# A change to a kernel

A Trainium2 kernel in raw Bass. Each change is traced through the code before it is run; then its result is given, and at the end why.

## The inputs

From the reference program:

~~~python
D_MODEL = 1024
BATCH = 1
SEQ = 512
DEPTH = 1
HEAD_DIM = 64
ATTN_HEADS = 8
ATTN_WIDTH = ATTN_HEADS * HEAD_DIM
ROPE_DIM = HEAD_DIM // 4
ROPE_THETA = 500000.0
DILATED_PATTERNS = ((128, 1), (512, 4), (2048, 16))
HG_HEADS = 4
HG_EXPAND = 128
HG_VDIM = 128
HG_KDIM = HG_HEADS * HG_EXPAND
HG_WIDTH = HG_HEADS * HG_VDIM
HG_CHUNK = 64
MIX_WIDTH = ATTN_WIDTH + HG_WIDTH
IN_SIZES = (ATTN_WIDTH, ATTN_WIDTH, ATTN_WIDTH, HG_KDIM, HG_KDIM, HG_WIDTH, HG_WIDTH)
IN_COLS = sum(IN_SIZES)
D_FF = 2816
EPS = 1e-6
NEG_INF = -1e30
DEPTH_2 = 2
N_HEADS = 8
N_KV = 2
HPG = N_HEADS // N_KV
ATTN_W = N_HEADS * HEAD_DIM
KV_W = N_KV * HEAD_DIM
CONV_CH = D_MODEL - ATTN_W
CONV_W = 3
D_MIX = ATTN_W + CONV_CH
CMP_BLOCK = 32
CMP_STRIDE = 16
CMP_HIDDEN = 256
SEL_BLOCK = 64
SEL_TOPN = 16
WINDOW = 512
WIN_QBLOCK = 128
SEL_QCHUNK = 64
N_EXPERTS = 8
TOP_K = 2
D_FF_EXPERT = 1408
N_DENSE = (DEPTH_2 + 1) // 2
N_MOE = DEPTH_2 // 2
ALPHA = (2 * DEPTH_2) ** 0.25
LN_EPS = 1e-5
def setup_inputs(seed=0):
    out = dict(first_inputs(seed))
    for name, value in second_inputs(seed + 1).items():
        if name != "x":
            out[name + "_2"] = value
    return out
def setup_inputs(seed=0):
    import zlib
    import numpy as np
    out = dict(_drawn_inputs(seed))
    spreads = {}
    factors = {'ffn1_norm': 3.188,
     'q_norm': 8.0,
     'k_norm': 8.0,
     'hg_out_norm': 4.497,
     'ffn2_norm': 5.525,
     'cmp_pos_2': 5.023,
     'cmp_b1_2': 8.0,
     'cmp_b2_2': 8.0}
    for name, (base, spread) in spreads.items():
        noise = np.random.default_rng([zlib.crc32(name.encode()), seed]).standard_normal(out[name].shape)
        drawn = base * np.exp(spread * noise) if base else spread * noise
        out[name] = jnp.asarray(drawn.astype(out[name].dtype))
    for name, factor in factors.items():
        out[name] = (out[name] * factor).astype(out[name].dtype)
    return out
~~~

## The kernel

This version passes the check below. Parts that the changes do not touch are left out, as marked.

~~~python
from contextlib import ExitStack
import numpy as np
import concourse.bass as bass
from concourse import mybir
F32 = mybir.dt.float32
F32R = mybir.dt.float32r
I32 = mybir.dt.int32
U32 = mybir.dt.uint32
ALU = mybir.AluOpType
ACT = mybir.ActivationFunctionType
AX = mybir.AxisListType
P = 128
S = 512
NT = S // P
D = 1024
KD = D // P
FF = 2816 // P
FF_PARTS = (12, 10)
HD = 64
HEADS = 8
SCALE = float(HD) ** -0.5
EPS = 1e-6
# ... lines 23 to 28 stand in the diff
ALPHA = 4.0 ** 0.25
NE = 8
FE = 1408 // P
CAP = 160
# ... lines 33 to 35 left out
EXTRA = (2 * S - NE) // CAP
PLAN = 16
NPAD = NCMP + 1
# ... lines 39 to 41 left out
DEALT = (20,) + (7,) * 8 + (8,) * 16 + (9,) * 4
WIN = 4 * NCMP
TILE = P * P // P
UPS = 12
# ... lines 46 to 52 stand in the diff
NCONST = 6 * P
def vector_columns():
    at, col = 0, {}
    names = [("ffn1_norm", 8), ("mix_norm", 8), ("ffn2_norm", 8), ("q_norm", 1), ("k_norm", 1),
# ... lines 57 to 65 left out
def stream_plan():
# ... lines 67 to 71 left out
        for part, n in enumerate(FF_PARTS):
# ... lines 73 to 82 left out
    for l in (1, 2):
        stage(f"in{l}", [ITEM] * 4)
        stage(f"tok{l}", [KD * 280])
# ... lines 86 to 91 left out
def build(nc, t, out):
    sizes, first = stream_plan()
    with ExitStack() as ctx:
        def sb(name, shape, dt=F32, on=ctx):
            return on.enter_context(nc.sbuf_tensor(name, shape, dt))
        def sem(name):
            return ctx.enter_context(nc.semaphore(name))
# ... lines 99 to 167 left out
        with ExitStack() as moe:
# ... lines 169 to 171 left out
            xtok = sb("xtok", [P, NT, D], on=moe)
            raw_m = sb("raw_m", [P, RAWS, 2 * D], on=moe)
            wmh = sb("wmh", [P, SPLITS, 2 * D], F32R, on=moe)
            wml = sb("wml", [P, SPLITS, 2 * D], F32R, on=moe)
            lastrow = sb("lastrow", [P, 2 * D], on=moe)
            xrow = sb("xrow", [P, D], on=moe)
            xrow_t = sb("xrow_t", [TAIL, D], on=moe)
# ... lines 179 to 185 left out
            y_rows = sb("y_rows", [P, D], on=moe)
            y_tail = sb("y_tail", [P, 256], on=moe)
# ... lines 188 to 200 left out
            nxt = sb("nxt", [P, 3, 2], on=moe)
            cur = sb("cur", [P, 2], on=moe)
            over = sb("over", [1, 4, (BLOCKS - 1) * NE], on=moe)
            match = sb("match", [1, 2, EXTRA, (BLOCKS - 1) * NE], on=moe)
# ... lines 205 to 210 stand in the diff
        def vec(name):
            at, n = VCOL[name]
            return vecs[:, at:at + n]
        raw_loaded = [sem("raw_loaded0"), sem("raw_loaded1")]
        hi_ready, lo_ready, item_done, evac_done = (sem(n) for n in ("hi_ready", "lo_ready", "item_done", "evac_done"))
        consts_loaded, vecs_loaded, stored = sem("consts_loaded"), sem("vecs_loaded"), sem("stored")
        x_loaded = [sem(f"x_loaded{i}") for i in range(KD)]
        raw_first, hi_first, lo_first = sem("raw_first"), sem("hi_first"), sem("lo_first")
        r_sq, r_sum, r_stat, r_rstd, r_turned, u_ready = (sem(n) for n in (
            "r_sq", "r_sum", "r_stat", "r_rstd", "r_turned", "u_ready"))
        silu_ready, gated_ready, hidden_hi, hidden_lo = (sem(n) for n in ("silu_ready", "gated_ready", "hidden_hi", "hidden_lo"))
        x_hi, x_lo = sem("x_hi"), sem("x_lo")
        act_chain, dve_chain = sem("act_chain"), sem("dve_chain")
        n_sum, n_sq, n_stat, n_rstd, n_out, n_mean, n_ctr, n_bias = (sem(n) for n in (
# ... lines 225 to 233 left out
        splits = ["ffn1", "mix", "mixed0", "ffn2", "ln_in", "mixed1", "ln1_0", "ln2_0", "mixed2", "tok"]
# ... lines 235 to 253 left out
        b_scores, b_max, b_exp, b_probs, b_turned, b_copied, b_pv = (sem(n) for n in (
            "b_scores", "b_max", "b_exp", "b_probs", "b_turned", "b_copied", "b_pv"))
        q_sq, q_stat, q_rstd, q_normed, q_turned, q_done = (sem(n) for n in (
            "q_sq", "q_stat", "q_rstd", "q_normed", "q_turned", "q_done"))
        tables1 = sem("tables1")
        g_act, g_dve = sem("g_act"), sem("g_dve")
        h_att, h_masked, h_turned, h_ktok, h_upd, h_state, h_out, h_sq, h_stat, h_rstd, h_rec = (sem(n) for n in (
# ... lines 261 to 268 left out
        x_free, qk_hi, qk_lo, p_half, p_evac, h_hi, h_lo = (sem(n) for n in (
# ... lines 270 to 273 left out
        def flat(ap):
            return ap.rearrange("p a s -> p (a s)")
# ... lines 276 to 283 left out
        def pe_block1_mixer(pe):
# ... lines 285 to 312 left out
            def updates(h):
# ... lines 314 to 316 left out
                for c in range(NCHUNK - 1):
                    rows = slice((c % 2) * CHUNK, (c % 2) * CHUNK + CHUNK)
# ... lines 319 to 342 left out
            def dense_tok(n, tt, i):
                k = (i + 4) % KD
                cols, tok = slice(k * 256, (k + 1) * 256), slice(tt * P, (tt + 1) * P)
# ... lines 346 to 385 left out
            def scores(s):
# ... lines 387 to 391 left out
                for product in range(3):
                    for g in range(2):
                        rows, at, q, k = spread(c, g, i)
# ... lines 395 to 475 left out
        def act_gates(act, step):
            if step == 0:
# ... lines 478 to 480 left out
                nc.scalar.activation(flat(hf), flat(hf), ACT.Sigmoid).then_inc(g_act, 1)
                act.preload_act_table_set(LN_EXP)
            if step == 1:
                act.wait_ge(g_dve, 3)
                nc.scalar.activation(flat(hf), flat(hf), ACT.Ln).then_inc(g_act, 1)
# ... lines 486 to 493 left out
            if step == 4:
                act.wait_ge(evac_done, first["inh"] + 6)
                nc.scalar.activation(flat(hg), flat(hg), ACT.Silu).then_inc(g_act, 1)
                act.preload_act_table_set(LN_EXP)
        def dve_gates(dve, chain, step):
            if step == 0:
# ... lines 500 to 502 left out
                nc.vector.tensor_tensor(lbv[:, 2], lb[:, 4:8], lbv[:, 0], ALU.subtract).then_inc(g_dve, 1)
# ... lines 504 to 524 left out
            if step == 2:
# ... lines 526 to 529 left out
                nc.vector.tensor_tensor(to, gc[:, :, :, CHUNK - 1:CHUNK].to_broadcast([P, 2, 2 * NCHUNK, CHUNK]), gc,
                                        ALU.subtract).then_inc(g_dve, 1)
# ... lines 532 to 535 left out
        def act_block1_mixer(act, chain):
# ... lines 537 to 549 left out
            def keys(h):
# ... lines 551 to 553 left out
                nc.scalar.copy(flat(ktok), ps[:, 3]).then_inc(h_ktok, 1)
# ... lines 555 to 568 left out
            def hold(c):
# ... lines 570 to 576 left out
                nc.scalar.copy(flat(xh[:, held(c)]), flat(pqk[:, 2 * c:2 * c + 2])).then_inc(qk_hi, 1)
# ... lines 578 to 628 left out
        def dve_block1_mixer(dve, chain):
# ... lines 630 to 667 left out
            def finish(h):
# ... lines 669 to 675 left out
                nc.vector.tensor_tensor(recurrent(wl, h), hn[:, 2], recurrent(wh, h).bitcast(F32), ALU.subtract).then_inc(h_lo, 1)
            def hold(c):
                dve.wait_ge(qk_hi, c + 1)
                nc.vector.tensor_tensor(flat(xl[:, held(c)]), flat(pqk[:, 2 * c:2 * c + 2]), flat(xh[:, held(c)]).bitcast(F32),
                                        ALU.subtract).then_inc(qk_lo, 1)
# ... lines 681 to 724 left out
            def out_lo(c):
                dve.wait_ge(x_hi, MIX0 + c + 1)
                nc.vector.tensor_tensor(xl[:, c], ps[:, 6 + c % 2], xh[:, c].bitcast(F32), ALU.subtract).then_inc(x_lo, 1)
# ... lines 728 to 744 left out
        q_hi, d_window, d_hi, d_lo = (sem(n) for n in ("q_hi", "d_window", "d_hi", "d_lo"))
        d_hidden, d_gelu, d_small, d_keys, d_chain = (sem(n) for n in ("d_hidden", "d_gelu", "d_small", "d_keys", "d_chain"))
        c_scores, c_shifted, c_exp, c_probs, c_turned, c_copied = (sem(n) for n in (
            "c_scores", "c_shifted", "c_exp", "c_probs", "c_turned", "c_copied"))
        v_half, v_u, v_gated, v_conv, gates_ready, tables2 = (sem(n) for n in (
            "v_half", "v_u", "v_gated", "v_conv", "gates_ready", "tables2"))
        o_done, o_hi, o_lo = sem("o_done"), sem("o_hi"), sem("o_lo")
# ... lines 752 to 768 left out
        def pe_mixer(pe, l, mixed_early):
# ... lines 770 to 818 left out
            for i in range(NT):
                for c in range(4):
                    for part, src in enumerate((qh, ql)):
                        for g in range(2):
                            rows, at = slice(g * HD, g * HD + HD), (i % 2) * 256 + c * 2 * NPAD
# ... lines 824 to 826 left out
            def scores(s):
# ... lines 828 to 833 left out
                for product in range(3):
                    for g in range(2):
                        rows = slice(g * HD, g * HD + HD)
# ... lines 837 to 894 left out
        def act_mixer(act, chain, l):
# ... lines 896 to 898 left out
            for j in range(4):
# ... lines 900 to 908 left out
                else:
                    act.wait_ge(item_done, n + 1)
                    dst = qh[:, 2 * j - 2:2 * j] if j < 3 else kh[:]
                    nc.scalar.copy(flat(dst), flat(ps[:, in_bank(l + 1, j):in_bank(l + 1, j) + 2])).then_inc(q_hi, 1)
# ... lines 913 to 984 left out
        def dve_mixer(dve, chain, l):
# ... lines 986 to 989 left out
            for j in range(4):
# ... lines 991 to 996 left out
                if j == 0:
# ... lines 998 to 1000 left out
                    for kv in range(2):
# ... lines 1002 to 1004 left out
                        for g in range(2):
                            src = ps[g * HD:(g + 1) * HD, in_bank(l + 1, 0) + kv].rearrange("p (m c r) -> p c m r", c=8, r=2)
                            for par in range(2):
                                rows = slice(par * HD, par * HD + HD)
# ... lines 1009 to 1017 left out
                        if kv:
                            dve.sem_inc(evac_done, 1)
                        hi, lo = windows(kv)[:, :, 0], windows(kv)[:, :, 1]
                        nc.vector.tensor_tensor(lo, wnf.rearrange("p c g n -> p c (g n)"), hi.bitcast(F32),
                                                ALU.subtract).then_inc(d_lo, 1)
                else:
                    hi, lo = (qh[:, 2 * j - 2:2 * j], ql[:, 2 * j - 2:2 * j]) if j < 3 else (kh[:], kl[:])
                    dve.wait_ge(q_hi, 3 * l + j)
                    nc.vector.tensor_tensor(flat(lo), flat(ps[:, in_bank(l + 1, j):in_bank(l + 1, j) + 2]), flat(hi).bitcast(F32),
                                            ALU.subtract).then_inc(evac_done, 1)
# ... lines 1028 to 1033 left out
            for j in range(4):
# ... lines 1035 to 1037 left out
                if j % 2 == 0:
                    dve.sem_inc(evac_done, 1)
# ... lines 1040 to 1049 left out
                dve.sem_inc(d_hidden, 1)
# ... lines 1051 to 1068 left out
            def conv_out(q):
# ... lines 1070 to 1077 left out
                dve.sem_inc(v_conv, 1)
            half_split(nb + 1, 0)
            dve.wait_ge(d_small, l + 1)
            for g in range(2):
                rows = slice(g * HD, g * HD + HD)
# ... lines 1083 to 1090 left out
            nc.vector.tensor_tensor(kcs[:, NPAD:2 * NPAD], kcf[:], kcs[:, 0:NPAD].bitcast(F32), ALU.subtract).then_inc(d_keys, 1)
# ... lines 1092 to 1094 left out
            for g in range(2):
# ... lines 1096 to 1105 left out
                nc.vector.tensor_tensor(rows16, rows16, cst[:, g, 0].unsqueeze(2).to_broadcast([P, 16, NPAD]),
                                        ALU.subtract).then_inc(c_shifted, 1)
# ... lines 1108 to 1141 left out
            def out_lo(t):
# ... lines 1143 to 1145 left out
                nc.vector.tensor_tensor(ql[:, :, cols], ps[:, 6 + t % 2].rearrange("p (c q) -> p c q", c=4),
                                        qh[:, :, cols].bitcast(F32), ALU.subtract).then_inc(o_lo, 1)
            for s in range(STEPS + 4):
# ... lines 1149 to 1170 left out
                for c in range(4):
                    if s == chunk_end(8 + c) + 3:
                        dve.wait_ge(x_hi, base + c + 1)
                        nc.vector.tensor_tensor(conv_part(wl, c), cy[:, c], conv_part(wh, c).bitcast(F32), ALU.subtract).then_inc(x_lo, 1)
        def cs_flat(g):
            return cs[:, g].rearrange("p i c n -> p (i c n)")
        m_turned, m_rows, m_logits, m_logits_out, m_folded, m_pair, m_pair_exp, m_picked, m_ranks, m_list = (sem(n) for n in (
            "m_turned", "m_rows", "m_logits", "m_logits_out", "m_folded", "m_pair", "m_pair_exp", "m_picked", "m_ranks", "m_list"))
        tables3, rows_stored = sem("tables3"), sem("rows_stored")
        e_raw = [sem(f"e_raw{i}") for i in range(RAWS)]
        e_hi, e_lo, e_done, e_pick, e_index, e_gidx, e_gather, e_xturn, e_xhi, e_xlo, e_xtail = (sem(n) for n in (
            "e_hi", "e_lo", "e_done", "e_pick", "e_index", "e_gidx", "e_gather", "e_xturn", "e_xhi", "e_xlo", "e_xtail"))
# ... lines 1183 to 1191 stand in the diff
        for name, width in MTAB:
            tab[name] = mtab[:, at:at + width]
            at += width
        iota, upper, ones, iota8, fold = (tab[n] for n in ("iota", "upper", "ones", "iota8", "fold"))
        router = tab["router"].rearrange("p (k e) -> p k e", e=32)
        rows_dram = nc.dram_tensor("token_rows", [S, D], F32, kind="Internal").ap()
        y_dram = nc.dram_tensor("expert_rows", [2 * S + CAP + 8, D], F32, kind="Internal").ap()
        y_quarters = y_dram.rearrange("r (g c) -> (r g) c", g=4)
# ... lines 1200 to 1203 left out
        def moe_size(n):
            n %= NI
            return 8 * up_size(n // 2) if n < UPS else D * min(2, FE - 2 * (n - UPS))
        def sp_moe(sp):
            def load(expert, n):
                src = t["moe"][bass.ds(expert * NI + n, 1) if not isinstance(expert, int) else slice(expert * NI + n, expert * NI + n + 1)]
                sp.dma_start(raw_m[:, n % RAWS, 0:moe_size(n)],
                             src.rearrange("o p c -> (o p) c")[:, 0:moe_size(n)]).then_inc(e_raw[n % RAWS], 16)
            sp.wait_ge(evac_done, len(sizes))
            for n in range(RAWS):
                load(0, n)
            sp.dma_start(lastrow[:], t["lastrow"].to_broadcast([P, 2 * D])).then_inc(lastrow_loaded, 16)
            for tt in range(NT):
                sp.wait_ge(m_rows, 2 * tt + 2)
                sp.dma_start(rows_dram[tt * P:(tt + 1) * P], xtok[:, tt]).then_inc(rows_stored, 16)
# ... lines 1219 to 1224 stand in the diff
                expert = sp.value_load(plan[0:1, 1, bass.ds(q + 1, 1)], min_val=0, max_val=NE - 1)
# ... lines 1226 to 1240 stand in the diff
            sp.wait_ge(stored, 16 * NT)
        def pool_moe(pool):
            def gather():
# ... lines 1244 to 1259 stand in the diff
                pool.sem_inc(e_ready, 1)
                pool.indirect_dma_start(y_dram, bass.IndirectOffsetOnAxis(ap=sidx[:, 0:1], axis=0), y_rows[:], None).then_inc(e_scatter, 16)
# ... lines 1262 to 1267 stand in the diff
                g = k % 4
                pe.wait_ge(n_bias, KD * LN["ln1_1"] + k + 1)
                mm = nc.tensor.matmul(ps[32 * g:32 * g + 32, 4], router[:, k], xT[:, k], start=(k < 4), stop=(k >= 4))
            mm.then_inc(m_logits, 1)
            def turn_rows(b):
# ... lines 1273 to 1275 left out
                for kk in range(4):
                    mm = nc.tensor.transpose(ps[:, b % 4, kk * P:(kk + 1) * P], xT[:, 4 * kh + kk, tt * P:(tt + 1) * P], ident)
# ... lines 1278 to 1301 left out
            def turn_x(p, part):
                pe.wait_ge(e_gather, p * 32 + 32)
                for k in range(4):
                    mm = nc.tensor.transpose(ps[:, part, k * P:(k + 1) * P],
                                             xrow[:, (4 * part + k) * P:(4 * part + k + 1) * P], ident)
                if part:
                    for k in range(KD):
                        mm = nc.tensor.transpose(ps[:, 2, k * TAIL:(k + 1) * TAIL], xrow_t[:, k * P:(k + 1) * P],
                                                 ident[0:TAIL, 0:TAIL])
                mm.then_inc(e_xturn, 1)
            index(0)
            turn_x(0, 0)
# ... lines 1314 to 1320 stand in the diff
                    grp, half = n // 2, n % 2
                    w, j = up_size(grp), grp // 2
                    if n == 0:
                        pe.wait_ge(e_xtail, p + 1)
                    loaded(n)
                    if half == 0 and grp >= 2:
                        pe.wait_ge(e_glu, p * 6 + (grp - 1))
                    if n == 2:
                        pe.wait_ge(e_y_act, p + 1)
                    for k in range(4):
                        both = raw_m[:, n % RAWS, 2 * w * k:2 * w * (k + 1)].rearrange("p (b c) -> p b c", b=2)
                        for g in range(ways(j)):
                            mm = nc.tensor.matmul(ps[32 * g:32 * g + 32, 2 + grp % 2, 0:P], xg_tail[:, 4 * half + k],
                                                  both[:, :, HD * g:HD * (g + 1)], start=(half == 0 and k == 0),
                                                  stop=(half == 1 and k == 3))
                    return mm
                def up_full(n):
                    grp, half = n // 2, n % 2
# ... lines 1339 to 1341 left out
                    pe.wait_ge(e_lo, p * NI + (n + 1))
                    for k in range(4):
                        kk = 4 * half + k
                        cols = slice(2 * w * k, 2 * w * (k + 1))
                        dst = ps[:, grp % 2, 0:2 * w]
                        nc.tensor.matmul(dst, xg_hi[:, kk], wmh[:, n % SPLITS, cols], start=(kk == 0), stop=False)
                        nc.tensor.matmul(dst, xg_hi[:, kk], wml[:, n % SPLITS, cols], start=False, stop=False)
                        mm = nc.tensor.matmul(dst, xg_lo[:, kk], wmh[:, n % SPLITS, cols], start=False, stop=(kk == KD - 1))
# ... lines 1350 to 1356 stand in the diff
                    rows = 32 * ways(j)
                    nc.tensor.transpose(ps[:, 5, 0:rows], hm_tail[0:rows, j], ident[0:rows, 0:rows]).then_inc(e_turn, 1)
                def chunks_of(n):
                    return range(2 * (n - UPS), min(2 * (n - UPS) + 2, FE))
                def down_tail(n):
# ... lines 1362 to 1365 left out
                    for c in chunks_of(n):
                        for g in range(4):
                            at = (c - chunks_of(n)[0]) * D + g * 256
                            mm = nc.tensor.matmul(ps[32 * g:32 * g + 32, 3, 0:256],
                                                  gg_tail[:, c // 4, TAIL * (c % 4):TAIL * (c % 4 + 1)],
                                                  raw_m[:, n % RAWS, at:at + 256], start=(c == 0), stop=(c == FE - 1))
                    return mm
                def down_full(n):
                    pe.wait_ge(e_glo, p * 3 + (chunks_of(n)[0] // 4 + 2))
                    pe.wait_ge(e_lo, p * NI + (n + 1))
                    for c in chunks_of(n):
                        for half in range(2):
                            at = (c - chunks_of(n)[0]) * D + half * S
                            cols = slice(at, at + S)
                            dst = ps[:, 6 + half]
# ... lines 1381 to 1384 left out
                for n in range(0, UPS, 4):
# ... lines 1386 to 1388 left out
                        turn_hidden(n // 4 - 1)
                    up_tail(n).then_inc(e_done, 1)
                    up_tail(n + 1).then_inc(e_done, 1)
                    up_tail(n + 2)
# ... lines 1393 to 1415 stand in the diff
                act.wait_ge(m_turned, b + 1)
                nc.scalar.copy(xtok[:, tt, kh * S:(kh + 1) * S], ps[:, b % 4]).then_inc(m_rows, 1)
            act.wait_ge(m_pair, 1)
            nc.scalar.activation(pair[:, 0], pair[:, 0], ACT.Exp).then_inc(m_pair_exp, 1)
            def split(p, n, ahead=0):
                act.wait_ge(e_raw[n % RAWS], ((p + ahead) * (NI // RAWS) + (n // RAWS + 1)) * 16)
                if not (isinstance(p, int) and n < SPLITS):
                    act.wait_ge(e_done, (p + ahead) * NI + (n - SPLITS + 1))
                cols = slice(0, moe_size(n))
                nc.scalar.copy(wmh[:, n % SPLITS, cols], raw_m[:, n % RAWS, cols]).then_inc(e_hi, 1)
# ... lines 1426 to 1431 left out
            split(0, 0)
            split(0, 1)
            act.sem_inc(e_y_act, 1)
            x_hi_part(0, 0)
# ... lines 1436 to 1442 stand in the diff
                    nc.scalar.activation(sil[:, grp % 2, 0:w], ps[:, grp % 2, 0:w], ACT.Silu)
                    nc.scalar.activation(sil_tail[0:rows, grp % 2], ps[0:rows, 2 + grp % 2, 0:HD],
                                         ACT.Silu).then_inc(e_silu, 1)
                def hidden(j):
# ... lines 1447 to 1449 left out
                    nc.scalar.copy(gg_tail[:, j, 0:32 * n], ps[:, 5, 0:32 * n]).then_inc(e_gtail, 1)
                for n in range(NI):
                    if n % 2 == 0 and 2 <= n <= UPS:
# ... lines 1453 to 1470 stand in the diff
                chain.then(nc.scalar.activation(mv[:, tt, 2:3], mv[:, tt, 1:2], ACT.Ln, bias=LN_EPS))
                nc.scalar.activation(mv[:, tt, 3:4], mv[:, tt, 2:3], ACT.Exp, scale=-0.5).then_inc(f_rstd, 1)
        def dve_moe(dve, chain):
# ... lines 1474 to 1476 left out
            nc.vector.tensor_copy(pcol[:, :, 1], tab["ids"])
# ... lines 1478 to 1488 left out
            nc.vector.tensor_tensor(pair[:, 0], top[:, :, 1], top[:, :, 0], ALU.subtract).then_inc(m_pair, 1)
# ... lines 1490 to 1492 left out
            nc.vector.tensor_tensor(is1, iota_b, at[:, :, 0:1].to_broadcast(wide), ALU.is_equal)
            chain.then(nc.vector.tensor_tensor(is2, iota_b, at[:, :, 1:2].to_broadcast(wide), ALU.is_equal))
# ... lines 1495 to 1500 left out
            nc.vector.scalar_tensor_tensor(by_token, is2, float(S), tab["ids"].unsqueeze(2).to_broadcast(wide), ALU.mult, ALU.add)
# ... lines 1502 to 1519 left out
            def indices(p):
                dve.wait_ge(e_index, p + 1)
                found = ps[:, 5, P:P + 8].rearrange("p (b c) -> p b c", b=2)
                nc.vector.tensor_copy(gidx[:], found[:, :, 1]).then_inc(e_gidx, 1)
                nc.vector.tensor_copy(nxt[:, 0], found[:, :, 0])
                nc.vector.tensor_tensor(nxt[:, 1], found[:, :, 3], tab["empty"], ALU.mult).then_inc(e_empty, 1)
                dve.wait_ge(e_empty, p + 1)
                nc.vector.tensor_tensor(nxt[:, 1], nxt[:, 1], found[:, :, 2], ALU.add).then_inc(e_next, 1)
# ... lines 1528 to 1539 left out
            wide = [1, EXTRA, more]
            turn = iota[0:1, 1:1 + EXTRA].unsqueeze(2).to_broadcast(wide)
            chain.then(nc.vector.tensor_tensor(match[:, 0], over[:, 2:3].to_broadcast(wide), turn, ALU.is_equal))
            for rowno, value in ((0, iota[0:1, NE:NE + more]), (1, over[:, 3])):
                chain.then(nc.vector.tensor_tensor(match[:, 1], match[:, 0], value.unsqueeze(1).to_broadcast(wide), ALU.mult))
                chain.then(nc.vector.tensor_reduce(plan_f[:, rowno, NE:NE + EXTRA], match[:, 1], AX.X, ALU.add))
            chain.then(nc.vector.tensor_scalar(plan_f[:, 0, NP_AT:NP_AT + 1], over[:, 1, more - 1:more], float(NE), None, ALU.add))
            chain.then(nc.vector.tensor_scalar(plan_f[:, 1, NP_AT:NP_AT + 1], plan_f[:, 0, NP_AT:NP_AT + 1], -1.0, None, ALU.add))
            nc.vector.tensor_copy(plan[:], plan_f[:]).then_inc(m_list, 1)
            def split(p, n, ahead=0):
                dve.wait_ge(e_hi, (p + ahead) * NI + (n + 1))
                cols = slice(0, moe_size(n))
                nc.vector.tensor_tensor(wml[:, n % SPLITS, cols], raw_m[:, n % RAWS, cols], wmh[:, n % SPLITS, cols].bitcast(F32),
                                        ALU.subtract).then_inc(e_lo, 1)
            def x_lo_part(p, part):
                dve.wait_ge(e_xhi, p * 2 + (part + 1))
                cols = slice(4 * part, 4 * part + 4)
                nc.vector.tensor_tensor(xg_lo[:, cols].rearrange("p k c -> p (k c)"), ps[:, part],
                                        xg_hi[:, cols].rearrange("p k c -> p (k c)").bitcast(F32), ALU.subtract).then_inc(e_xlo, 1)
            split(0, 0)
            split(0, 1)
            dve.sem_inc(e_stored, 1)
            dve.sem_inc(e_glo, 1)
            x_lo_part(0, 0)
# ... lines 1564 to 1570 stand in the diff
                    dve.wait_ge(e_silu, p * 6 + (grp + 1))
                    nc.vector.tensor_tensor(hm[:, 4 * j:4 * j + ng, HD * b:HD * (b + 1)],
                                            sil[:, b, 0:w].rearrange("p (g c) -> p g c", g=ng),
                                            ps[:, b, w:2 * w].rearrange("p (g c) -> p g c", g=ng), ALU.mult)
                    nc.vector.tensor_tensor(hm_tail[0:32 * ng, j, HD * b:HD * (b + 1)], sil_tail[0:32 * ng, b],
                                            ps[0:32 * ng, 2 + b, HD:P], ALU.mult).then_inc(e_glu, 1)
                def hidden(j):
                    dve.wait_ge(e_ghi, p * 3 + (j + 1))
                    n = ways(j)
# ... lines 1580 to 1585 stand in the diff
                    nc.vector.tensor_copy(cur[:], nxt[:, 0])
# ... lines 1587 to 1630 stand in the diff
                    finish(tt - 1)
            finish(NT - 1)
        @block.sync
        def _(sp):
            for part in range(2):
                sp.dma_start(by_part(raw[:, 0, 0:ITEM], part), by_part(t["ffn1_up"][0], part)).then_inc(
                    raw_loaded[0] if part else raw_first, 16)
            def load_items(n0, count, size, source):
                def step(n, slot, half, j):
                    if not (isinstance(n, int) and n < 2):
                        sp.wait_ge(lo_ready, n - 1)
                    at = source[j] if isinstance(j, int) else source[bass.ds(j, 1)].rearrange("o p c -> (o p) c")
                    if not (isinstance(n, int) and n == 0):
                        sp.dma_start(raw[:, slot, 0:size], at).then_inc(raw_loaded[slot], 16)
                item_loop(sp, n0, count, step)
# ... lines 1646 to 1659 left out
            for l in range(2):
                load_items(first[f"in{l + 1}"], 4, ITEM, t[f"in{l + 1}"][0:4])
                load_items(first[f"tok{l + 1}"], 1, KD * 280, t[f"tok{l + 1}"])
# ... lines 1663 to 1668 left out
        def act_split(n, slot, half, size):
            nc.scalar.wait_ge(raw_loaded[slot], (half + 1) * 16)
# ... lines 1671 to 1673 left out
        def dve_split(n, slot, half, size):
            nc.vector.wait_ge(hi_ready, n + 1)
            nc.vector.tensor_tensor(wl[:, slot, 0:size], raw[:, slot, 0:size], wh[:, slot, 0:size].bitcast(F32),
                                    ALU.subtract).then_inc(lo_ready, 1)
# ... lines 1678 to 1686 left out
            def then(self, ins):
                self.n += 1
                ins.then_inc(self.s, 1)
                self.eng.wait_ge(self.s, self.n)
# ... lines 1691 to 1748 left out
        def _(act):
# ... lines 1750 to 1767 left out
            def norm_stats(name, n):
# ... lines 1769 to 1777 left out
                nc.scalar.activation(mean_square, ps[:, 3], ACT.Square, scale=float(KD) ** 0.5).then_inc(n_sq, 1)
# ... lines 1779 to 1883 left out
        def _(dve):
            chain = Chain(dve, dve_chain)
            def rms_lo(name, c, i=None):
                dve.wait_ge(x_hi, split_base[name] + (c if i is None else i) + 1)
                nc.vector.scalar_tensor_tensor(xl[:, c], xT[:, c], vec(RMS_GAIN[name])[:, c:c + 1], xh[:, c].bitcast(F32),
                                               ALU.mult, ALU.subtract).then_inc(x_lo, 1)
# ... lines 1890 to 1896 left out
            def norm(name, n):
# ... lines 1898 to 1901 left out
                for k in range(KD):
                    nc.vector.tensor_tensor(xT[:, k], xT[:, k], ps[:, 3], ALU.subtract).then_inc(n_ctr, 1)
                dve.wait_ge(n_ctr, 2 * KD * (i + 1))
                dve.wait_ge(n_rstd, i + 1)
                def low(k):
                    dve.wait_ge(x_hi, split_base[name] + k + 1)
                    nc.vector.scalar_tensor_tensor(xl[:, k], xT[:, k], vec(b)[:, k:k + 1], xh[:, k].bitcast(F32), ALU.add,
                                                   ALU.subtract).then_inc(x_lo, 1)
# ... lines 1910 to 1917 left out
            def ffn(name, ups, old, new, after=None, norm_name=None):
                for part, count in enumerate(FF_PARTS):
                    n0 = first[f"{name}_up{part}"]
                    u0 = ups + (FF_PARTS[0] if part else 0)
                    def up(n, slot, half, j):
# ... lines 1923 to 1946 left out
                        nc.vector.tensor_tensor(lo, gated[:, slot], hi.bitcast(F32),
                                                ALU.subtract).then_inc(hidden_lo, 1)
# ... lines 1949 to 1991 left out
            for part in range(2):
                for c in range(4 * part, 4 * part + 4):
                    rms_lo("ffn1", c)
                    if c % 4 == 0:
                        dve.wait_ge(hi_ready if part else hi_first, 1)
                        nc.vector.tensor_tensor(by_part(wl[:, 0, 0:ITEM], part), by_part(raw[:, 0, 0:ITEM], part),
                                                by_part(wh[:, 0, 0:ITEM].bitcast(F32), part), ALU.subtract).then_inc(
# ... lines 1999 to 2039 left out
        def _(pe):
# ... lines 2041 to 2071 left out
            def columns(stage, count, chunks, hi_x, lo_x, ready, base, order=None, rms=None, norm=None):
                order = order or range(chunks)
                def step(n, slot, half, j):
# ... lines 2075 to 2085 left out
                    last = isinstance(j, int) and j == count - 1
# ... lines 2087 to 2149 left out
            def tokens(n, width):
                slot = n % 2
                wait_item(n)
                for tt in range(NT):
# ... lines 2154 to 2157 left out
                    tok = slice(tt * P, (tt + 1) * P)
# ... lines 2159 to 2201 left out
def expert_layout(wg, wu, wd):
# ... lines 2203 to 2211 left out
    rows = wd[:, np.array(order).reshape(-1)].reshape(NE, FE, P, D)
# ... lines 2213 to 2215 left out
def shape_constants():
# ... lines 2217 to 2223 left out
    half = HD // 8
# ... lines 2225 to 2245 left out
    tok = np.arange(NT)[None, :, None] * P + p[:, :, None]
# ... lines 2247 to 2250 left out
def lay_out(i):
# ... lines 2252 to 2284 left out
    for l in range(2):
# ... lines 2286 to 2292 left out
        pairs = np.arange(HEADS * HD).reshape(2, 4, HD).transpose(1, 0, 2).reshape(-1)
        u, bg, cg = (w[:, 1304 + 512 * n:1816 + 512 * n] for n in range(3))
        ucg = np.concatenate([u.reshape(D, 4, 1, P), cg.reshape(D, 4, 1, P)], axis=2).reshape(D, D)
        t[f"in{l + 1}"] = column_layout(np.concatenate([kc, vc, w[:, pairs], ks, kw, ucg, bg], axis=1))
        t[f"tok{l + 1}"] = token_layout(np.concatenate([vs, vw, w[:, 1280:1304]], axis=1), 280)
        t[f"cmp{l + 1}"] = np.ascontiguousarray(
            i["cmp_w1_2"][l].reshape(4, 8, P, 256).transpose(0, 2, 1, 3)).reshape(4, P, ITEM)
        w_o = i["w_o_2"][l]
        t[f"out{l + 1}"] = column_layout(np.concatenate([w_o[pairs], w_o[512:]], axis=0))
        small = np.zeros((P, 480), np.float32)
        w2 = i["cmp_w2_2"][l].reshape(2, 2, P, HD).transpose(0, 2, 1, 3)
        small[:, 0:256] = np.concatenate([w2[0], w2[0]], axis=2).reshape(P, 256)
        small[:, 256:384] = w2[1].reshape(P, P)
        small[:, 384:448] = i["cmp_b2_2"][l, 1][None, :]
        small[:, 448:480] = i["cmp_pos_2"][l].reshape(2, 16, P).transpose(2, 0, 1).reshape(P, 32)
# ... lines 2308 to 2311 left out
    q, tok = np.arange(P), np.arange(P)[:, None] + P * np.arange(NT)[None, :]
    empty = np.stack([2 * S + q, 2 * S + P + q % 32], axis=1)
    stretch = np.stack([q * 0 + 1, q * 0 + 4], axis=1)
    router = np.zeros((P, KD, 32), np.float32)
    router[:, :, 0:NE] = i["moe_router_2"][0].reshape(KD, P, NE).transpose(1, 0, 2)
# ... lines 2317 to 2323 stand in the diff
    return t
def kernel(**inputs):
    import concourse.bacc as bacc
    from concourse.bass_utils import run_bass_kernel_spmd
# ... lines 2328 to 2330 left out
    shape = (S, D)
# ... lines 2332 to 2334 left out
    return got.reshape(1, S, D)
~~~

## The check

Each version is built for the chip and then run in the instruction-level simulator with its race detector on. The run must end, and the outputs must be finite and agree with the reference within bounds. A version can fail by a data race, a semaphore race, a deadlock, NaN or inf, wrong values, a read of memory that it has not written, or a refusal by the build. The simulator fills memory that was never written with NaN and refuses most reads of bytes that still belong to an earlier tile.

## Change 1, to the kernel above

~~~diff
--- before.py
+++ after.py
@@ -23,6 +23,7 @@
 LN_EPS = 1e-5
 NEG = -1e30
 LN_EXP = "natural_log_exp_and_others"
+SILU = "silu_and_others"
 CHUNK = 64
 NCHUNK = S // CHUNK
 NCMP = S // 16 - 1
@@ -46,7 +47,8 @@
 NI = UPS + 6
 RAWS, SPLITS = 6, 3
 MTAB = (("iota", WIDE), ("upper", P), ("ones", P), ("iota8", NE), ("fold", NE), ("ids", NT), ("empty", 2), ("stretch", 2),
-        ("shift", 2), ("router", KD * 32))
+        ("shift", 2), ("router", KD * 32),
+        ("tokens", S))
 SLOT = 24 * TILE
 ITEM = 16 * TILE
 IDENT, ONES_D, ONES_H, ROT, HMASK, LESS_D = (P * i for i in range(6))
@@ -205,6 +207,9 @@
             plan_f = sb("plan_f", [1, 2, PLAN], on=moe)
             plan = sb("plan", [1, 2, PLAN], I32, on=moe)
             bn = sb("bn", [P, NT, 2, 6], on=moe)
+            yin = sb("yin", [P, 2, 2, D], on=moe)
+            onehot = sb("onehot", [P, 2, S], on=moe)
+            at_row = sb("at_row", [P, 3, 2], on=moe)
             mv = sb("mv", [P, NT, 4], on=moe)
         ps = ctx.enter_context(nc.psum_tensor("ps", [P, 8, S], F32))
         ident = consts[:, IDENT:IDENT + P]
@@ -1183,9 +1188,11 @@
         e_silu, e_glu, e_turn, e_ghi, e_gtail, e_glo, e_next, e_sidx, e_y_act, e_y_dve, e_scatter, e_stored = (sem(n) for n in (
             "e_silu", "e_glu", "e_turn", "e_ghi", "e_gtail", "e_glo", "e_next", "e_sidx", "e_y_act", "e_y_dve", "e_scatter", "e_stored"))
         e_cols, e_empty, e_wide, e_ready = sem("e_cols"), sem("e_empty"), sem("e_wide"), sem("e_ready")
-        lastrow_loaded = sem("lastrow_loaded")
-        y_loaded = [sem(f"y_loaded{i}") for i in range(NT)]
-        f_stat, f_rstd, f_row = sem("f_stat"), sem("f_rstd"), sem("f_row")
+        lastrow_loaded, e_row = sem("lastrow_loaded"), sem("e_row")
+        y_loaded = sem("y_loaded")
+        AT_BANK = (0, 4, 2, 6)
+        f_sum, f_stat, f_rstd, f_row = sem("f_sum"), sem("f_stat"), sem("f_rstd"), sem("f_row")
+        y_cleared, y_added, f_part = sem("y_cleared"), sem("y_added"), sem("f_part")
         NP_AT = PLAN - 1
         at = 0
         tab = {}
@@ -1219,6 +1226,11 @@
             for n in range(RAWS, NI):
                 sp.wait_ge(e_done, n - RAWS + 1)
                 load(0, n)
+                if n == RAWS:
+                    sp.wait_ge(y_added, 1)
+                if n < RAWS + 2 * NT:
+                    for part in (n - RAWS,):
+                        sp.dma_start(y_dram[part * P:(part + 1) * P], yin[:, 0, 0]).then_inc(y_cleared, 16)
             sp.wait_ge(m_list, 1)
             passes = sp.value_load(plan[0:1, 0, NP_AT:NP_AT + 1], min_val=NE, max_val=NE + EXTRA)
             with sp.Fori(0, passes - 1) as q:
@@ -1226,15 +1238,6 @@
                 for n in range(NI):
                     sp.wait_ge(e_done, q * NI + (NI + n - RAWS + 1))
                     load(expert, n)
-            last = sp.value_load(plan[0:1, 1, NP_AT:NP_AT + 1], min_val=NE - 1, max_val=NE + EXTRA - 1)
-            for n in range(2):
-                sp.wait_ge(e_done, last * NI + (NI + n - RAWS + 1))
-                sp.sem_inc(e_raw[n], 16)
-            sp.wait_ge(e_scatter, passes * 32)
-            for tt in range(NT):
-                for c in range(2):
-                    sp.dma_start(raw_m[:, 2 + tt, c * D:(c + 1) * D],
-                                 y_dram[c * S + tt * P:c * S + (tt + 1) * P]).then_inc(y_loaded[tt], 16)
             for tt in range(NT):
                 sp.wait_ge(f_row, tt + 1)
                 sp.dma_start(out[tt * P:(tt + 1) * P], xtok[:, tt]).then_inc(stored, 16)
@@ -1244,16 +1247,23 @@
                 pool.indirect_dma_start(xrow[:], None, rows_dram, bass.IndirectOffsetOnAxis(ap=gidx[:, 0:1], axis=0)).then_inc(e_gather, 16)
                 pool.indirect_dma_start(xrow_t[:], None, rows_dram,
                                         bass.IndirectOffsetOnAxis(ap=gidx[0:TAIL, 1:2], axis=0)).then_inc(e_gather, 16)
-            pool.wait_ge(e_gidx, 1)
-            pool.wait_ge(rows_stored, 16 * NT)
-            gather()
-            pool.wait_ge(m_list, 1)
-            passes = pool.value_load(plan[0:1, 0, NP_AT:NP_AT + 1], min_val=NE, max_val=NE + EXTRA)
-            with pool.Fori(0, passes) as p:
+            def gather_next(p):
                 pool.wait_ge(e_gidx, p + 2)
                 pool.wait_ge(e_xturn, p * 2 + 2)
                 pool.sem_inc(e_ready, 1)
                 gather()
+            pool.wait_ge(e_gidx, 1)
+            pool.wait_ge(rows_stored, 16 * NT)
+            gather()
+            nc.gpsimd.memset(yin[:, 0, 0], 0.0).then_inc(y_added, 1)
+            for tt in range(NT):
+                ins = nc.gpsimd.tensor_scalar(xtok[:, tt], xtok[:, tt], ALPHA, None, ALU.mult)
+            ins.then_inc(y_added, 1)
+            pool.wait_ge(m_list, 1)
+            passes = pool.value_load(plan[0:1, 0, NP_AT:NP_AT + 1], min_val=NE, max_val=NE + EXTRA)
+            with pool.Fori(0, passes - 1) as p:
+                gather_next(p)
+                pool.wait_ge(y_cleared, 16 * 2 * NT)
                 pool.wait_ge(e_y_act, p + 2)
                 pool.wait_ge(e_y_dve, p + 1)
                 pool.wait_ge(e_sidx, p + 1)
@@ -1262,6 +1272,16 @@
                 pool.indirect_dma_start(y_quarters, bass.IndirectOffsetOnAxis(ap=sidx[:, 1:2], axis=0), y_tail[:], None).then_inc(e_scatter, 16)
                 pool.wait_ge(e_scatter, p * 32 + 32)
                 pool.sem_inc(e_stored, 1)
+            for part in range(2):
+                pool.wait_ge(y_added, 2 + 4 * part)
+                for tt in (2 * part, 2 * part + 1):
+                    for c in range(2):
+                        pool.dma_start(yin[:, tt % 2, c], y_dram[c * S + tt * P:c * S + (tt + 1) * P]).then_inc(y_loaded, 16)
+                pool.wait_ge(y_loaded, 64 * (part + 1))
+                for tt in (2 * part, 2 * part + 1):
+                    for c in range(2):
+                        nc.gpsimd.tensor_tensor(xtok[:, tt], xtok[:, tt], yin[:, tt % 2, c], ALU.add).then_inc(y_added, 1)
+                        pool.wait_ge(y_added, 3 + 2 * tt + c)
         def pe_moe(pe):
             pe.wait_ge(tables3, 16)
             for k in range(KD):
@@ -1314,7 +1334,11 @@
             turn_x(0, 1)
             pe.wait_ge(m_list, 1)
             passes = pe.value_load(plan[0:1, 0, NP_AT:NP_AT + 1], min_val=NE, max_val=NE + EXTRA)
-            with pe.Fori(0, passes) as p:
+            def residual(tt):
+                pe.wait_ge(y_added, 4 + 2 * tt)
+                for half in range(2):
+                    nc.tensor.matmul(ps[:, AT_BANK[tt] + half], ident, xtok[:, tt, half * S:(half + 1) * S], start=True, stop=False)
+            def one_pass(p, final):
                 def loaded(n):
                     pe.wait_ge(e_raw[n % RAWS], p * (16 * NI // RAWS) + (16 * (n // RAWS) + 16))
                 def up_tail(n):
@@ -1350,7 +1374,7 @@
                     return mm
                 def turn_hidden(j):
                     pe.wait_ge(e_glu, p * 6 + (2 * j + 2))
-                    if j == 1:
+                    if j == 1 and not final:
                         pe.wait_ge(e_next, p + 2)
                     for g in range(ways(j)):
                         nc.tensor.transpose(ps[:, 4, g * P:(g + 1) * P], hm[:, 4 * j + g], ident)
@@ -1393,23 +1417,49 @@
                     up_tail(n + 3)
                     up_full(n + 2).then_inc(e_done, 1)
                     up_full(n + 3).then_inc(e_done, 1)
-                    if n == 4:
+                    if n == 4 and not final:
                         index(p + 1)
                 down_full(UPS)
                 down_full(UPS + 1)
                 turn_hidden(2)
-                turn_x(p + 1, 0)
+                if not final:
+                    turn_x(p + 1, 0)
                 down_tail(UPS).then_inc(e_done, 1)
                 down_tail(UPS + 1).then_inc(e_done, 1)
                 down_tail(UPS + 2)
                 down_tail(UPS + 3)
                 down_full(UPS + 2).then_inc(e_done, 1)
                 down_full(UPS + 3).then_inc(e_done, 1)
-                turn_x(p + 1, 1)
+                if not final:
+                    turn_x(p + 1, 1)
                 down_full(UPS + 4)
+                if final:
+                    residual(0)
+                    residual(1)
                 down_tail(UPS + 4).then_inc(e_done, 1)
                 down_tail(UPS + 5)
                 down_full(UPS + 5).then_inc(e_done, 1)
+            with pe.Fori(0, passes - 1) as p:
+                one_pass(p, False)
+            one_pass(pe.value_load(plan[0:1, 1, NP_AT:NP_AT + 1], min_val=NE - 1, max_val=NE + EXTRA - 1), True)
+            passes = pe.value_load(plan[0:1, 0, NP_AT:NP_AT + 1], min_val=NE, max_val=NE + EXTRA)
+            pe.wait_ge(e_y_dve, passes)
+            pe.wait_ge(e_y_act, passes + 1)
+            for tt in range(NT):
+                tok = slice(tt * P, (tt + 1) * P)
+                if tt >= 2:
+                    residual(tt)
+                for half in range(2):
+                    nc.tensor.matmul(ps[:, AT_BANK[tt] + half], onehot[:, 0, tok], y_rows[:, half * S:(half + 1) * S], start=False, stop=False)
+                for g in (0, 2, 1, 3):
+                    if g == 1:
+                        pe.wait_ge(f_part, 2 * tt + 2)
+                    rows = slice(32 * g, 32 * g + 32)
+                    mm = nc.tensor.matmul(ps[:, AT_BANK[tt] + g // 2, (g % 2) * 256:(g % 2) * 256 + 256], onehot[rows, 1, tok], y_tail[rows],
+                                          start=False, stop=(g % 2 == 1))
+                    if g % 2 == 0:
+                        mm.then_inc(f_part, 1)
+                mm.then_inc(f_sum, 1)
         def act_moe(act, chain):
             for b in range(8):
                 tt, kh = b // 2, b % 2
@@ -1436,7 +1486,7 @@
             x_hi_part(0, 1)
             act.wait_ge(m_list, 1)
             passes = act.value_load(plan[0:1, 0, NP_AT:NP_AT + 1], min_val=NE, max_val=NE + EXTRA)
-            with act.Fori(0, passes) as p:
+            def one_pass(p, final):
                 def silu(grp):
                     w, rows = up_size(grp), 32 * ways(grp // 2)
                     act.wait_ge(e_done, p * NI + (2 * grp + 2))
@@ -1453,18 +1503,22 @@
                         silu(n // 2 - 1)
                     if n in (6, 10, 14):
                         hidden((n - 6) // 4)
-                    if n == 14:
+                    if n == 14 and not final:
                         x_hi_part(p + 1, 0)
-                    if n == 16:
+                    if n == 16 and not final:
                         x_hi_part(p + 1, 1)
                     if n + 2 < NI:
                         split(p, n + 2)
-                    else:
+                    elif not final:
                         split(p, n + 2 - NI, 1)
                 act.wait_ge(e_done, p * NI + NI)
                 act.wait_ge(e_sidx, p + 1)
                 nc.scalar.activation(y_rows[:, 0:S], ps[:, 6], ACT.Copy, scale=cur[:, 0:1])
                 nc.scalar.activation(y_tail[:], ps[:, 3, 0:256], ACT.Copy, scale=cur[:, 1:2]).then_inc(e_y_act, 1)
+            act.preload_act_table_set(SILU)
+            with act.Fori(0, passes - 1) as p:
+                one_pass(p, False)
+            one_pass(act.value_load(plan[0:1, 1, NP_AT:NP_AT + 1], min_val=NE - 1, max_val=NE + EXTRA - 1), True)
             act.preload_act_table_set(LN_EXP)
             for tt in range(NT):
                 act.wait_ge(f_stat, tt + 1)
@@ -1564,7 +1618,7 @@
             x_lo_part(0, 1)
             dve.wait_ge(m_list, 1)
             passes = dve.value_load(plan[0:1, 0, NP_AT:NP_AT + 1], min_val=NE, max_val=NE + EXTRA)
-            with dve.Fori(0, passes) as p:
+            def one_pass(p, final):
                 def glu(grp):
                     w, j, b = up_size(grp), grp // 2, grp % 2
                     ng = ways(j)
@@ -1580,6 +1634,9 @@
                     cols = slice(4 * j, 4 * j + n)
                     nc.vector.tensor_tensor(gg_lo[:, cols].rearrange("p k c -> p (k c)"), ps[:, 4, 0:n * P],
                                             gg_hi[:, cols].rearrange("p k c -> p (k c)").bitcast(F32), ALU.subtract).then_inc(e_glo, 1)
+                def chain_row(ins, i):
+                    ins.then_inc(e_row, 1)
+                    dve.wait_ge(e_row, p * 3 + (i + 1))
                 def current():
                     dve.wait_ge(e_stored, p + 1)
                     dve.wait_ge(e_next, p + 1)
@@ -1587,44 +1644,52 @@
                     nc.vector.tensor_tensor(nxt[:, 2], nxt[:, 1], tab["stretch"], ALU.mult).then_inc(e_wide, 1)
                     dve.wait_ge(e_wide, p + 1)
                     nc.vector.tensor_tensor(sidx[:], nxt[:, 2], tab["shift"], ALU.add).then_inc(e_sidx, 1)
+                def place():
+                    chain_row(nc.vector.tensor_tensor(at_row[:, 0], nxt[:, 1], tab["empty"], ALU.subtract), 0)
+                    chain_row(nc.vector.tensor_scalar(at_row[:, 1], at_row[:, 0], float(S), -float(S), ALU.is_ge, ALU.mult), 1)
+                    chain_row(nc.vector.tensor_tensor(at_row[:, 2], at_row[:, 0], at_row[:, 1], ALU.add), 2)
+                    for part in range(2):
+                        nc.vector.tensor_scalar(onehot[:, part], tab["tokens"], at_row[:, 2, part:part + 1], None, ALU.is_equal)
                 for n in range(NI):
                     if n % 2 == 0 and 2 <= n <= UPS:
                         glu(n // 2 - 1)
                     if n in (6, 10, 14):
                         hidden((n - 6) // 4)
-                    if n == 14:
+                    if n == 14 and not final:
                         x_lo_part(p + 1, 0)
-                    if n == 16:
+                    if n == 16 and not final:
                         x_lo_part(p + 1, 1)
                     if n + 2 < NI:
                         split(p, n + 2)
-                    else:
+                    elif not final:
                         split(p, n + 2 - NI, 1)
-                    if n == 1:
-                        current()
-                    if n == 3:
+                    if n == 3 and not final:
                         row = dve.value_load(plan[0:1, 0, bass.ds(p + 1, 1)], min_val=0, max_val=BLOCKS * NE - 1)
                         expert = dve.value_load(plan[0:1, 1, bass.ds(p + 1, 1)], min_val=0, max_val=NE - 1)
                         choose(p + 1, bass.ds(row, 1), bass.ds(expert, 1))
-                    if n == 8:
+                    if n == 5:
+                        current()
+                        place()
+                    if n == 8 and not final:
                         dve.wait_ge(e_gather, p * 32 + 32)
                         dve.wait_ge(e_sidx, p + 1)
                         indices(p + 1)
                 dve.wait_ge(e_done, p * NI + NI)
                 nc.vector.tensor_scalar(y_rows[:, S:D], ps[:, 7], cur[:, 0:1], None, ALU.mult).then_inc(e_y_dve, 1)
+            with dve.Fori(0, passes - 1) as p:
+                one_pass(p, False)
+            one_pass(dve.value_load(plan[0:1, 1, NP_AT:NP_AT + 1], min_val=NE - 1, max_val=NE + EXTRA - 1), True)
             def finish(tt):
                 dve.wait_ge(f_rstd, tt + 1)
-                chain.then(nc.vector.scalar_tensor_tensor(xtok[:, tt], xtok[:, tt], mv[:, tt, 0:1], lastrow[:, 0:D],
+                chain.then(nc.vector.scalar_tensor_tensor(xtok[:, tt], flat(ps[:, AT_BANK[tt]:AT_BANK[tt] + 2]), mv[:, tt, 0:1], lastrow[:, 0:D],
                                                           ALU.subtract, ALU.mult))
                 nc.vector.scalar_tensor_tensor(xtok[:, tt], xtok[:, tt], mv[:, tt, 3:4], lastrow[:, D:2 * D],
                                                ALU.mult, ALU.add).then_inc(f_row, 1)
             dve.wait_ge(lastrow_loaded, 16)
             for tt in range(NT):
-                dve.wait_ge(y_loaded[tt], 32)
-                chain.then(nc.vector.scalar_tensor_tensor(xtok[:, tt], xtok[:, tt], ALPHA, raw_m[:, 2 + tt, 0:D], ALU.mult, ALU.add))
-                chain.then(nc.vector.tensor_tensor(xtok[:, tt], xtok[:, tt], raw_m[:, 2 + tt, D:2 * D], ALU.add))
+                dve.wait_ge(f_sum, tt + 1)
                 for half in range(2):
-                    ins = nc.vector.bn_stats(bn[:, tt, half], xtok[:, tt, half * S:(half + 1) * S])
+                    ins = nc.vector.bn_stats(bn[:, tt, half], ps[:, AT_BANK[tt] + half])
                 chain.then(ins)
                 nc.vector.bn_aggr(mv[:, tt, 0:2], bn[:, tt].rearrange("p h s -> p (h s)")).then_inc(f_stat, 1)
                 if tt >= 1:
@@ -2317,7 +2382,8 @@
     parts = {"iota": np.broadcast_to(np.concatenate([q, P + q % 32]), (P, WIDE)), "upper": q[:, None] < q[None, :],
              "ones": np.ones((P, P)), "iota8": np.broadcast_to(np.arange(NE), (P, NE)),
              "fold": q[:, None] % 32 == np.arange(NE)[None, :], "ids": tok, "empty": -empty, "stretch": stretch,
-             "shift": empty * stretch + np.stack([q * 0, q // 32], axis=1), "router": router.reshape(P, KD * 32)}
+             "shift": empty * stretch + np.stack([q * 0, q // 32], axis=1), "router": router.reshape(P, KD * 32),
+             "tokens": np.broadcast_to(np.arange(S), (P, S))}
     t["mtab"] = np.concatenate([np.asarray(parts[n], np.float32) for n, _ in MTAB], axis=1)
     t["lastrow"] = np.stack([i["ln2_g_2"][1], i["ln2_b_2"][1]]).reshape(1, 2 * D)
     t["moe"] = expert_layout(i["moe_wg_2"][0], i["moe_wu_2"][0], i["moe_wd_2"][0])
~~~

### Trace

1. The diff in order.
- SILU is a table-set name. MTAB gains "tokens" (512 columns).
- yin [P,2,2,D], onehot [P,2,S] and at_row [P,3,2] are added in SBUF.
- Semaphores e_row, f_sum, y_cleared, y_added and f_part are new; y_loaded becomes a single semaphore; AT_BANK = (0,4,2,6).
- SP clears y_dram with eight DMAs from yin. It loses the extra e_raw increments and the y loads.
- Pool: memset of yin, xtok scaled by ALPHA, loop of passes-1 trips, then y loads and adds.
- PE, ACT and DVE: passes-1 looped passes plus a final one. PE adds residual and one-hot matmuls into AT_BANK. ACT preloads SILU.
- DVE: current() moves from n==1 to n==5, place() is new, and the tail reads PSUM.
- lay_out adds the token row.

2. Clearing. Do the counts meet? `if n < RAWS + 2 * NT` covers n = 6..13, parts 0..7, rows 0..1023 = 2S. Eight DMAs give 128, and Pool waits `16 * 2 * NT` = 128, the full total. The source is written by the memset, which brings y_added to 1, and SP waits for 1 at n == 6. The memset follows the first gather, which needs e_gidx 1 and rows_stored 64; SP issued those stores earlier. No cycle forms, and every scatter follows the clear.

3. Pool, xtok. Scaling follows `pool.wait_ge(rows_stored, 16 * NT)`, so the ACT copies and SP reads of xtok are over. y_added reaches 2 at the fourth tensor_scalar. The adds then bring 3,4 (tt=0), 5,6 (tt=1), 7,8 and 9,10. The waits `3 + 2 * tt + c` match each. Part 1 waits 6 before refilling yin slots 0 and 1. y_loaded is awaited at 64 and 128, full totals with no later DMA in flight. Refilling yin follows y_cleared 128. The y_dram reads follow `e_scatter, p * 32 + 32` of the last trip.

4. Loop counts with passes = 8.
- Looped trips are p = 0..6, final p = 7, from plan row 1 = passes - 1.
- e_gidx: indices(0) plus seven gives 8; the last gather_next(6) waits 8. e_xturn reaches 16; it waits 14. Gathers number 8.
- e_stored: 1 initial plus 7 = 8; current() in the final pass waits 8.
- e_y_act: 1 + 8 = 9; PE waits passes + 1 = 9. e_y_dve: 8 against 8.
- e_raw: SP loads eight experts, and the ahead splits are skipped in the final pass, so the removed fake increments are no longer wanted.

5. current() at n==5. Could it block e_stored? e_stored p+1 needs Pool trip p-1, which waits only on pass p-1 and earlier. indices(p+1) at n==8 still comes after current and place, so nxt is not overwritten first. PE's e_next p+2 at j==1 comes after its index(p+1) at n==4, whose choose runs on DVE at n==3. This does not deadlock.

6. place(). `nxt[:, 1]` minus tab["empty"] (stored as -empty) is nxt + empty, the destination row, consistent with "shift" adding empty*stretch. For row 700: is_ge gives 1, times -512, sum 188. For an empty slot 1024+q the result is 512+q, matching no token 0..511. Tail empties give 640 or more. The chain_row waits reach p*3+3 before at_row[:, 2] serves as the pointer scalar; the Trainium skill's Vector engine page reports stale reads of such a scalar when no semaphore stands between two consecutive ops. Tail partition 32g+r carries quarter g of tail row r, agreeing with sidx's q//32 and with `onehot[rows, 1, tok], y_tail[rows]`.

7. Early residual into banks 0,1 and 4,5 in the final pass. Are their readers done? Banks 0,1 last held up group 5; turn_hidden(2) waited e_glu p*6+6, which follows SiLU and the product. Bank 4 holds the last hidden transpose; down_full(16) waits e_glo p*3 + 8//4 + 2 = p*3+4, which with the initial increment means the third gg_lo is done.

8. Bank 5: ACT's gg_tail copy for j=2 increments e_gtail, and down_tail(UPS+4), its consumer, comes after residual(1). Is there a race with residual(1)? down_full(16) also waits e_lo p*NI+17. That is DVE's split of n=16, which waits e_hi p*NI+17. ACT issues that split at n==14 after hidden(2). The Trainium skill's TensorE page makes ACT strict FIFO, so the gg_tail copy ended before that increment. The write is ordered. turn_hidden's dropped e_next wait guarded an index that the final pass does not issue.

9. Later residuals. Banks 2,3 and 6,7 are written after e_y_dve and e_y_act; the y_tail copy carrying e_y_act comes after the y_rows copy from bank 6, so banks 3, 6 and 7 are drained. Bank 2's last glu ended before e_glu 6.

10. Row tiles. K=32 matmuls at rows 32g could collide in a bank, as the PSUM page of the Trainium skill warns. The order is g=0 to bank B, g=2 to B+1, then `pe.wait_ge(f_part, 2 * tt + 2)`, then g=1 to B and g=3 to B+1. For tt=3 the wait is 8 and increments are 8. Each bank sees two row tiles, separated by the wait. residual's start=True covers all 512 columns and 128 partitions; later matmuls add without start. The first half's last write carries stop=False, and that flag has no effect on hardware.

11. The tail. f_sum rides on g=3, and matmuls complete in order. bn_stats reads one bank of 512; finish reads two adjacent banks as its only PSUM tensor. PE meanwhile writes other banks. xtok is overwritten after f_rstd, past the residual read. y_rows and onehot are complete by e_y_dve and e_y_act.

12. Legality and space. Pool touches only SBUF; transfers by Pool and SP keep dtype. The memory pages do not bar a 32-row start at 96. Growth is 16 + 4 + 2 KiB plus 24 bytes; the total cannot be formed from the printed lines. The name "silu_and_others" cannot be confirmed; Copy is in every set, and an activation's set is loaded anyway where needed.

13. Weighing. No fault was found. The riskiest new access is residual(1) into bank 5, closed by down_full's `pe.wait_ge(e_lo, p * NI + (n + 1))`; what remains open is the space total and the set name. The forecast is a pass.

Verdict before the run: it passes the check (chance of passing: 80 in 100).

### Result

The version passed the check. It also gave the right result on a Trainium2 chip.

## Why change 1 passed

A near version failed with a data race:

~~~text
RaceCondition: Single-core race (core 0)
READ(xtok) without proper synchronization with prior op WRITE(xtok) which is Pool instruction #107, but this READ is only synchronized with Pool instructions through #106.
Prior Instruction I-1277 :  PL TensorScalarPtr out=[dt.float32@xtok_set:[[4096, 128], [1, 1024]]] in=[dt.float32@xtok_set:[[4096, 128], [1, 1024]], 1.4142135623730951] op0=AluOpType.mult reverse0=False op1=AluOpType.bypass reverse1=False apply_transpose=False is_tensor_scalar_addr=False is_scalar_tensor_tensor=False is_tensor_tensor_scan=False negate_second_output=False 
[cut]
~~~

From that version to this one:

~~~diff
--- before.py
+++ after.py
@@ -1274,6 +1274,5 @@
                 pool.sem_inc(e_stored, 1)
             for part in range(2):
-                if part:
-                    pool.wait_ge(y_added, 6)
+                pool.wait_ge(y_added, 2 + 4 * part)
                 for tt in (2 * part, 2 * part + 1):
                     for c in range(2):
~~~

The easiest break was Pool reading back its own scaling. Pool issues `nc.gpsimd.tensor_scalar(xtok[:, tt], xtok[:, tt], ALPHA, None, ALU.mult)` four times, and only the last increments y_added, from 1 to 2. Later Pool's `tensor_tensor(xtok[:, tt], xtok[:, tt], yin[:, tt % 2, c], ALU.add)` reads those rows. In part 0, `pool.wait_ge(y_added, 2 + 4 * part)` waits for 2, so scaling has completed.

The near version waited only `if part:`, for 6, leaving the first add (tt=0, c=0) unguarded; the wait for 3 after it covers the later ones. Its message names the scaling as prior write, Pool instruction #107, with the read ordered only through #106. The reader's line is cut, but the first add is the only xtok read in the printed code that the added wait newly orders after the scaling. #106 is likely the memset, whose y_added 1 SP awaits before the clears that Pool awaits through y_cleared.

The deciding rule is the checker's, shown by the message: Pool program order alone does not order a write before a later Pool read. The GPSIMD page warns of stale reads where a different core wrote. Here both operands cover all 128 partitions from start 0, so each core rereads its own share, and harm to the near version on the chip is not shown. For part 1, the wait for 6 repeats the `pool.wait_ge(y_added, 3 + 2 * tt + c)` after the last add of part 0, which already holds back refilling yin until the first four adds finish.

The trace in hindsight. The forecast was right. Step 3 holds the deciding lines and counts them correctly (2 after scaling, then 3 to 10). It never says that the part 0 wait for 2 orders the first add after the scaling, and step 13 names another access as riskiest.

Step 10 is false: "The first half's last write carries stop=False". That bank's last write is g=1, and `stop=(g % 2 == 1)` gives True. Step 7 is wrong that both banks 0 and 1 last held up group 5: by `ps[:, grp % 2, 0:2 * w]` bank 0 last held group 4 and bank 1 group 5, and the wait for e_glu p*6+6 covers both.

The pass settles step 12's doubts, the space total and the set name, for this build. Step 8's consumer of the gg_tail copy is printed, as down_tail's matmul reads `gg_tail[:, c // 4, TAIL * (c % 4):TAIL * (c % 4 + 1)]`; the waits at the head of down_tail are left out.

To carry over. When a change makes Pool read what an earlier Pool instruction wrote, look for a wait on the writer's completion before the first read, including the first loop trip; this checker reported a race where that wait was skipped.
